# A change to a kernel

A Trainium2 kernel in raw Bass. Each change is traced through the code before it is run; then its result is given, and at the end why.

## The inputs

From the reference program:

~~~python
D_MODEL = 1024
BATCH = 1
SEQ = 1024
DEPTH = 1
GRID_W = 64
CTX_LEN = 256
HEAD_DIM = 64
DIFF_HEADS = 4
DIFF_V_DIM = 2 * HEAD_DIM
GQA_HEADS = 8
GQA_KV_HEADS = 2
MIX_WIDTH = DIFF_HEADS * DIFF_V_DIM + GQA_HEADS * HEAD_DIM
IN_SIZES = (DIFF_HEADS * 2 * HEAD_DIM, DIFF_HEADS * 2 * HEAD_DIM, DIFF_HEADS * DIFF_V_DIM,
            GQA_HEADS * HEAD_DIM, GQA_KV_HEADS * HEAD_DIM, GQA_KV_HEADS * HEAD_DIM)
IN_WIDTH = sum(IN_SIZES)
ROPE_THETA = 10000.0
Q_BLOCK = 128
N_EXPERTS = 64
N_GROUPS = 8
TOPK_GROUPS = 4
TOP_K = 8
EXPERT_DIM = 256
SHARED_DIM = 256
ROUTED_SCALE = 2.5
EXPERT_BLOCK = 256
N_MOD = 6
EPS = 1e-6
kernel_name = "hybrid_diffattn_gqa_moe_dit_block"
_drawn_inputs = setup_inputs
def setup_inputs(seed: int = 0) -> dict:
    key = jax.random.key(seed)
    ks = jax.random.split(key, 32)
    f32 = jnp.float32
    def nrm(k, shape, scale):
        return jax.random.normal(k, shape, f32) * scale
    def gain(k, shape):
        return 1.0 + 0.1 * jax.random.normal(k, shape, f32)
    L, D = DEPTH, D_MODEL
    return {
        "x": nrm(ks[0], (BATCH, SEQ, D), 1.0),
        "c": nrm(ks[1], (BATCH, D), 1.0),
        "ctx": nrm(ks[2], (BATCH, CTX_LEN, D), 1.0),
        "c_ctx": nrm(ks[3], (D,), 1.0),
        "w_mod": nrm(ks[4], (L, D, N_MOD * D), D ** -0.5),
        "b_mod": nrm(ks[5], (L, N_MOD * D), 0.02),
        "g_pre_mix": gain(ks[6], (L, D)),
        "g_post_mix": gain(ks[7], (L, D)),
        "w_in": nrm(ks[8], (L, D, IN_WIDTH), D ** -0.5),
        "q_norm_g": gain(ks[9], (L, HEAD_DIM)),
        "k_norm_g": gain(ks[10], (L, HEAD_DIM)),
        "lambda_q1": nrm(ks[11], (L, HEAD_DIM), 0.1),
        "lambda_k1": nrm(ks[12], (L, HEAD_DIM), 0.1),
        "lambda_q2": nrm(ks[13], (L, HEAD_DIM), 0.1),
        "lambda_k2": nrm(ks[14], (L, HEAD_DIM), 0.1),
        "subln_g": gain(ks[15], (L, DIFF_V_DIM)),
        "w_out": nrm(ks[16], (L, MIX_WIDTH, D), MIX_WIDTH ** -0.5),
        "g_pre_ffn": gain(ks[17], (L, D)),
        "g_post_ffn": gain(ks[18], (L, D)),
        "w_router": nrm(ks[19], (L, D, N_EXPERTS), D ** -0.5),
        "router_bias": nrm(ks[20], (L, N_EXPERTS), 0.01),
        "w_exp_gate": nrm(ks[21], (L, N_EXPERTS, D, EXPERT_DIM), D ** -0.5),
        "w_exp_up": nrm(ks[22], (L, N_EXPERTS, D, EXPERT_DIM), D ** -0.5),
        "w_exp_down": nrm(ks[23], (L, N_EXPERTS, EXPERT_DIM, D), EXPERT_DIM ** -0.5),
        "w_sh_gate": nrm(ks[24], (L, D, SHARED_DIM), D ** -0.5),
        "w_sh_up": nrm(ks[25], (L, D, SHARED_DIM), D ** -0.5),
        "w_sh_down": nrm(ks[26], (L, SHARED_DIM, D), SHARED_DIM ** -0.5),
    }
def setup_inputs(seed=0):
    import zlib
    import numpy as np
    out = dict(_drawn_inputs(seed))
    spreads = {}
    factors = {}
    for name, (base, spread) in spreads.items():
        noise = np.random.default_rng([zlib.crc32(name.encode()), seed]).standard_normal(out[name].shape)
        drawn = base * np.exp(spread * noise) if base else spread * noise
        out[name] = __import__('jax').numpy.asarray(drawn.astype(out[name].dtype))
    for name, factor in factors.items():
        out[name] = (out[name] * factor).astype(out[name].dtype)
    return out
~~~

## The kernel

This version passes the check below. Parts that the changes do not touch are left out, as marked.

~~~python
import math
from contextlib import ExitStack
import numpy as np
import concourse.bass as bass
from concourse import mybir
F32 = mybir.dt.float32
F32R = mybir.dt.float32r
BF16 = mybir.dt.bfloat16
I32 = mybir.dt.int32
U32 = mybir.dt.uint32
ALU = mybir.AluOpType
ACT = mybir.ActivationFunctionType
AX = mybir.AxisListType
P = 128
D = 1024
KD = D // P
SEQ, CTX = 1024, 256
NT, NC = SEQ // P, CTX // P
# ... lines 19 to 37 left out
WS = 5
# ... lines 39 to 41 left out
LAG = 3
# ... lines 43 to 48 left out
    def at(self, name, shape, dt, offset):
        return self.nc.alloc_sbuf_tensor_at(name, shape, dt, offset=self.base + offset)
    def pb(self, st, name, shape, dt=F32):
        return st.enter_context(self.nc.psum_tensor(name, shape, dt))
    def sem(self, st, name):
        return st.enter_context(self.nc.semaphore(name))
# ... lines 55 to 63 left out
def front(b, a, ident, rows, nlam, mhalf, vv, q_d, k_d):
# ... lines 65 to 79 left out
    LAG = 2
    GROUPS = [(range(2, 6), 256), (range(6, 10), 768), (range(0, 2), 0)]
    XSLOT = {t: s for s, t in enumerate((2, 3, 4, 5, 6, 7))}
    XSLOT.update({8: 0, 9: 1, 0: 2, 1: 3})
    XORDER = (2, 3, 4, 5, 6, 7, 8, 9, 0, 1)
    def stored(u, j):
        return sum(32 if CH[units[turned[i]][0]][2] == "q" else 64 for i in range(u, j, 2))
# ... lines 87 to 97 left out
    for n in range(NU + LAG):
# ... lines 99 to 101 left out
        if n - LAG in turned:
            turns.append(("qk", n - LAG))
    turn_no = {what: i for i, what in enumerate(turns)}
# ... lines 105 to 107 left out
    with ExitStack() as ph:
# ... lines 109 to 184 left out
        def n_turned(n):
            return sum(1 for m in turned if m < n)
        def n_normed(n):
            return sum(1 for m in normed if m < n)
        @block.gpsimd
        def _(pool):
# ... lines 191 to 199 left out
            for i, t in enumerate(XORDER):
# ... lines 201 to 214 left out
        def _(sp):
# ... lines 216 to 232 left out
            def store(n):
# ... lines 234 to 238 left out
                for part, st in enumerate((sH, sL)):
# ... lines 240 to 264 left out
            for n in range(NU + LAG):
# ... lines 266 to 273 left out
                if n - LAG in turned:
                    store(n - LAG)
# ... lines 276 to 285 left out
        def _(act):
# ... lines 287 to 290 left out
            for j, v in enumerate(("lambda_q1", "lambda_k1", "lambda_q2", "lambda_k2")):
# ... lines 292 to 302 left out
            def w_high(c, k):
# ... lines 304 to 311 left out
                act.activation(wH[:, m % WR, 0:w], raw[:, m % RAW, 0:w], ACT.Copy).then_inc(s_wh, 1)
# ... lines 313 to 321 left out
            def turned_high(n):
# ... lines 323 to 328 left out
                act.activation(sH[:, j % 2, 0:pairs], psT[:, i % 2, 0:pairs * P].rearrange("p (j n) -> p j n", n=P), ACT.Copy,
                               scale=SCALE if kind == "q" else 1.0).then_inc(s_Th, 1)
            def out_chunk(n):
# ... lines 332 to 336 left out
                if kind == "v":
                    act.wait_ge(s_T, turn_no["h", 2, KD - 1] + 1)
                    act.activation(vv[:, t, 0:512], psC[:, n % 4], ACT.Copy).then_inc(s_che, 1)
# ... lines 340 to 343 left out
                if kind == "kv":
                    act.wait_ge(s_T, turn_no["h", 2, KD - 1] + 1)
                    act.activation(vv[:, t, 512:640], psC[:, n % 4, w:w + P], ACT.Copy)
                act.activation(qk[:, n % 2, 0:w], psC[:, n % 4, 0:w], ACT.Copy).then_inc(s_che, 1)
# ... lines 348 to 360 left out
            for n in range(NU + LAG):
# ... lines 362 to 378 left out
                if n - LAG in turned:
                    turned_high(n - LAG)
                if n in SPREADS and LATER[SPREADS[n]][0] == B2:
# ... lines 382 to 384 left out
                    act.activation(rows[:, r, half * MC:(half + 1) * MC], psB[:], ACT.Copy).then_inc(s_row, 1)
# ... lines 386 to 391 left out
        def _(dve):
# ... lines 393 to 503 left out
            for n in range(NU + LAG):
# ... lines 505 to 522 left out
                if n - LAG in turned:
                    turned_low(n - LAG)
# ... lines 525 to 539 left out
        def _(pe):
# ... lines 541 to 546 left out
            def t_h(g, k):
# ... lines 548 to 552 left out
                for e, t in enumerate(tiles):
# ... lines 554 to 576 left out
            for n in range(NU + LAG):
                if n < NU:
# ... lines 579 to 583 left out
                    for k in range(KD):
# ... lines 585 to 589 left out
                        for i, (H, W) in enumerate(((hH, wH), (hL, wH), (hH, wL))):
# ... lines 591 to 598 left out
                if n - LAG in turned:
                    t_qk(n - LAG)
# ... lines 601 to 614 left out
def attention(b, a, ident, rows, nlam, mhalf, moe, wa, vv, q_d, k_d, o_d, rows_d, slot_d, y2_d):
    nc = b.nc
    mask, total, before, ones, first_row, token = moe
# ... lines 618 to 627 left out
    first = [sum(n_rows(v) for v in range(u)) for u in range(NU + 1)]
    n_diff = [sum(1 for v in range(u) if units[v][0] == "d") for u in range(NU + 1)]
    n_mix = [sum(4 for v in range(u) if units[v][0] == "d") for u in range(NU + 1)]
# ... lines 631 to 639 left out
        at = (r % 2) * 512 + (r // 2) * P if units[u][0] == "d" else r * P
# ... lines 641 to 657 left out
    n_mixp = [sum(len(mixes(v, True)) for v in range(u)) for u in range(NU + 1)]
    n_mixd = [sum(len(mixes(v, False)) for v in range(u)) for u in range(NU + 1)]
    with ExitStack() as ph:
# ... lines 661 to 705 left out
        S = psS[:].rearrange("p b n -> p (b n)")
# ... lines 707 to 740 left out
        def _(pool):
            def load_k(hd):
                pool.dma_start(k2[:, hd], k_d[hd].rearrange("e d n -> (e d) n")).then_inc(s_k[hd // 2], 16)
            def load_q(u):
# ... lines 745 to 748 left out
                for part, dst in enumerate((qh, ql)):
# ... lines 750 to 785 left out
        def _(act):
# ... lines 787 to 805 left out
            def out_p(u, kt):
# ... lines 807 to 810 left out
                act.activation(pd[:, g % KEEP], pT(u, kt), ACT.Copy).then_inc(s_ev, 1)
            def out_o(u):
# ... lines 813 to 815 left out
                act.activation(oT[:], psO[:], ACT.Copy).then_inc(s_oT, 1)
# ... lines 817 to 905 left out
        def _(pe):
# ... lines 907 to 934 left out
            def pv(u, kt):
# ... lines 936 to 941 left out
                    pe.wait_ge(s_of, u)
                if kind == "d":
                    nc.tensor.matmul(psO[:], vv[:, kt, p * DIFF_V:(p + 1) * DIFF_V], pd[:, g % KEEP],
                                     start=(kt == 0), stop=(kt == KT_N - 1)).then_inc(s_pv, 1)
                else:
                    for half, k in enumerate((kt - 1, kt)):
                        last = nc.tensor.matmul(psO[half * HD:(half + 1) * HD], vv[:, k, 512 + p * HD:512 + (p + 1) * HD],
                                                pd[:, (u * KT_N + k) % KEEP], start=(k < 2), stop=(k >= KT_N - 2))
                    last.then_inc(s_pv, 2)
            def back(u):
                pe.wait_ge(s_oT, u + 1)
                for j in range(4):
                    if units[u][0] == "d":
                        last = nc.tensor.transpose(psO[:, j * P:(j + 1) * P], oT[:, j * P:(j + 1) * P], ident[:])
                    else:
                        pe.wait_ge(s_id, 1)
                        last = nc.tensor.matmul(psO[:, j * HD:(j + 1) * HD], oT[:, j * P:(j + 1) * P], id2[:], start=True, stop=True)
                last.then_inc(s_ob, 1)
            for r in range(n_rows(0)):
                qk(0, r)
            qk(1, 0)
            qk(1, 1)
            LAG = 3
            for u in range(NU):
                at = rows_at(u)
                for kt in range(KT_N):
                    tr(u, kt)
                    if kt == 1 and u >= 1:
                        back(u - 1)
                    if kt >= LAG:
                        pv(u, kt - LAG)
                    if kt in at:
                        qk(u + 1, at[kt])
                for kt in range(KT_N - LAG, KT_N):
                    if u + 2 < NU:
                        if kt == KT_N - LAG:
                            qk(u + 2, 0)
                        if kt == KT_N - 1:
                            qk(u + 2, 1)
                    pv(u, kt)
            back(NU - 1)
def place(pool, slot_d, p8, token, s_slots, t):
    for k in range(TOPK):
        pool.indirect_dma_start(slot_d, bass.IndirectOffsetOnAxis(ap=p8[:, t % 2, k:k + 1], axis=0), token[:, t:t + 1], None,
                                bounds_check=E * SEQ).then_inc(s_slots[t % 2], 16)
def load_expert(eng, a, ring, s_w, n, parts=range(3)):
    u, s = n % WS, s_w[n % WS]
    gu = ring[:, u, 0:4096].rearrange("p (k n) -> p k n", k=KD)
    for part in parts:
        if part == 0:
            eng.dma_start(gu[:, :, 0:FE], a["w_exp_gate"][0, n].rearrange("(p k) n -> p k n", k=KD)).then_inc(s, 16)
        if part == 1:
            eng.dma_start(gu[:, :, FE:], a["w_exp_up"][0, n].rearrange("(p k) n -> p k n", k=KD)).then_inc(s, 16)
        if part == 2:
            eng.dma_start(ring[:, u, 4096:6144].rearrange("p (k n) -> p k n", k=2),
                          a["w_exp_down"][0, n].rearrange("(k p) n -> p k n", p=P)).then_inc(s, 16)
def tail(b, a, ident, rows, mhalf, moe, wa, p8, s_slots, s_w, o_d, x1_d, h2_d, y_d, slot_d, rows_d, out):
    nc = b.nc
    mask, total, before, ones, first_row, token = moe
    NA = wa.shape[1]
    NM = (E - 1) // WS
    G = TABLE // P
    NS = KD // 2
    RING = 8
    K = 1024
    with ExitStack() as ph:
        wH = b.at("w_out_high", [P, KD, D], F32R, 16 * K)
        wL = b.at("w_out_low", [P, KD, D], F32R, 48 * K)
        wb = b.at("w_out_rest", [P, KD - NA, D], F32, 80 * K)
        ot = b.at("o_in", [P, D], F32, 128 * K)
        xr = b.at("x_in", [P, D], F32, 132 * K)
        oH = b.at("oT_high", [P, KD, P], F32R, 136 * K)
        oL = b.at("oT_low", [P, KD, P], F32R, 140 * K)
        x1 = b.at("x1_row", [P, D], F32, 144 * K)
        h2 = b.at("h2_row", [P, D], F32, 148 * K)
        w_g = b.at("w_shared_gu", [P, KD, 2 * FE], F32, 152 * K)
        w_d = b.at("w_shared_down", [P, 2, D], F32, 168 * K)
        hT = b.at("h2T", [P, 4, KD, P], F32, 176 * K)
# ... lines 1020 to 1026 stand in the diff
        junk = b.at("square_junk", [P, D], BF16, 12 * K)
        w_r = b.at("w_router_sb", [P, KD, E], F32, 14 * K)
        small = 203 * K + 512
        bias = b.at("router_bias_row", [P, E], F32, small)
        rw = b.at("router_work", [P, 6, E], F32, small + 256)
        r8 = b.at("router_small", [P, 6, 8], F32, small + 1792)
        ms = b.at("mean_squares", [P, 2, 8], F32, small + 1984)
        part = b.at("block_numbers", [P, G], F32, small + 2048)
        step_row = b.at("ring_steps", [P, NM], F32, small + 2080)
        tw = b.at("table_work", [P, 4, E], F32, 9 * K)
        one = b.at("ones_row", [P, E], F32, 10 * K)
        onesb = b.at("ones_bf", [P, P], BF16, 10 * K + 256)
        ci = b.at("count_int", [P, E], I32, 10 * K + 512)
        wide = b.at("block_work", [P, 2, G, E], F32, 10 * K + 768)
        col = b.at("columns", [P, 8, G], F32, 11 * K + 768)
        cl = b.at("block_columns", [P, 3, G], F32, 11 * K + 832)
        xg = [b.at(f"gathered{u}", [P, D + E], F32, u * 4352) for u in range(2)]
        misc = 8704
        ir = b.at("e_index_ring", [P, RING], U32, misc)
        gi = [b.at(f"e_gather_index{u}", [P, 1], U32, misc + 32 + 32 * u) for u in range(2)]
        si = [b.at(f"e_target_index{u}", [P, 1], U32, misc + 96 + 32 * u) for u in range(2)]
        wt = [b.at(f"e_weight{u}", [P, 1], F32, misc + 160 + 32 * u) for u in range(2)]
        xH = b.at("gatheredT_high", [P, KD, P], F32R, 9 * K)
        tab = b.at("block_table", [1, 4, TABW], I32, 13 * K)
        eH = b.at("w_gate_up_high", [P, KD, 2 * FE], F32R, 16 * K)
        eL = b.at("w_gate_up_low", [P, KD, 2 * FE], F32R, 32 * K)
        dh = b.at("w_down_high", [P, 2, D], F32R, 48 * K)
        dl = b.at("w_down_low", [P, 2, D], F32R, 56 * K)
        xL = b.at("gatheredT_low", [P, KD, P], F32R, 64 * K)
        ye = [b.at(f"e_y{u}", [P, D], F32, (68 + 4 * u) * K) for u in range(2)]
        gae = b.at("e_gate_a", [P, FE], F32, 76 * K)
        gbe = b.at("e_gate_b", [P, FE], F32, 77 * K)
        aH = b.at("e_actT_high", [P, 2, P], F32R, 78 * K)
        aL = b.at("e_actT_low", [P, 2, P], F32R, 79 * K)
        ring = b.at("w_experts", [P, WS, 6144], F32, 80 * K)
        xtA = b.at("x1_tiles", [P, 6, D], F32, 176 * K)
        xtB = b.at("x1_tiles_last", [P, 2, D], F32, 80 * K)
        g2 = b.at("gain_row", [P, D], F32, 88 * K)
        yB = b.at("y_tiles_last", [P, 2, D], F32, 92 * K)
        yA = b.at("y_tiles", [P, 6, D], F32, 104 * K)
        yo = b.at("y_tiles_odd", [P, NT, D], F32, 128 * K)
        fj = b.at("f_square", [P, 2, D], BF16, 160 * K)
        fm = b.at("f_mean", [P, 3, NT], F32, 164 * K)
        psT = b.pb(ph, "ps_t", [P, 2, 512])
        psY = b.pb(ph, "ps_y", [P, 2, 512])
        psD = b.pb(ph, "ps_d", [P, 2, 512])
        psR = b.pb(ph, "ps_r", [P, 512])
        psG = b.pb(ph, "ps_g", [P, 512])
        S = {n: b.sem(ph, "r_" + n) for n in (
            "weights", "rest", "wH", "wL", "T", "Te", "oL", "proj", "sqP", "rs1", "x1", "sqX", "rs2", "h2", "logit", "expR", "gu",
            "silu", "act", "down", "yout", "routed", "rows", "dve", "pool")}
        s_o = b.sem(ph, "o_loaded")
# ... lines 1079 to 1085 stand in the diff
        s_tab = b.sem(ph, "t_ready")
        X = {n: b.sem(ph, "e_" + n) for n in (
            "xT", "xH", "xL", "wH", "wL", "wused", "gu", "silu", "act", "aTp", "aH", "dh", "dl",
            "dn", "y", "weight", "rows", "target", "landed", "carry", "zeroed", "ended")}
        s_scat = [b.sem(ph, f"e_scattered{u}") for u in range(2)]
        s_gather = [b.sem(ph, f"e_gathered{u}") for u in range(2)]
        s_index = [b.sem(ph, f"e_index_loaded{u}") for u in range(2)]
        s_sum = b.sem(ph, "f_sum")
        s_sq = b.sem(ph, "f_sq")
        s_rs = b.sem(ph, "f_rs")
        s_out = b.sem(ph, "f_out")
        s_st = b.sem(ph, "f_stored")
        block = ph.enter_context(nc.Block())
        NW = 5
        LAST = NT + LAG + 1
        used = [(E - u + WS - 1) // WS * 48 for u in range(WS)]
        s_odd = [(s_o, NT * 16), (s_xr, NT * 16), (s_w[2], used[2]), (s_w[3], used[3])]
        turns = [("o", 0, 0), ("o", 0, 1)]
        for t in range(LAST + 1):
            if 1 <= t <= NT:
                turns += [("h", t - 1, 0), ("h", t - 1, 1)]
            if t + 1 < NT:
                turns += [("o", t + 1, 0), ("o", t + 1, 1)]
            if 0 <= t - 2 - LAG < NT:
                turns += [("a", t - 2 - LAG, 0)]
            if 2 <= t <= NT + 1:
                turns += [("r", t - 2, 0)]
        turn_no = {what: i for i, what in enumerate(turns)}
        copied = [w for w in turns if w[0] != "r"]
# ... lines 1115 to 1120 stand in the diff
        def read(eng, c, at, hi):
            return eng.value_load(tab[0:1, c, ds(at, 1)], min_val=0, max_val=hi)
        def blocks(eng, body):
            count = eng.value_load(tab[0:1, 3, E:E + 1], min_val=1, max_val=NBLK // 2)
            with eng.Fori(0, count) as i:
                for u in range(2):
                    body(i, i * 2 + u, u)
            return count
        def y_tile(t):
            return yA[:, t] if t < 6 else yB[:, t - 6]
        def x1_tile(t):
            return xtA[:, t] if t < 6 else xtB[:, t - 6]
        @block.sync
        def _(sp):
            def load_o(t):
                sp.dma_start(ot[:], o_d[t * P:(t + 1) * P, :]).then_inc(s_o, 16)
            def load_x(t):
                sp.dma_start(xr[:], a["tokens"][CTX + t * P:CTX + (t + 1) * P, :]).then_inc(s_xr, 16)
            def landed(n):
                sp.wait_ge(s_w[n % WS], (n // WS + 1) * 48)
                sp.sem_inc(X["landed"], 1)
            def finished(n):
                done = read(sp, 3, n, NBLK)
                sp.wait_ge(X["dn"], done * 2 + 1)
            load_o(0)
            sp.dma_start(wb[:], a["w_out"][0, NA * P:, :].rearrange("(k p) n -> p k n", p=P)).then_inc(S["rest"], 16)
            load_x(0)
            sp.dma_start(w_r[:], a["w_router"][0].rearrange("(p k) n -> p k n", k=KD)).then_inc(S["weights"], 16)
            sp.dma_start(bias[:], a["router_bias"].broadcast_to([P, E])).then_inc(S["weights"], 16)
            sp.dma_start(w_g[:, :, 0:FE], a["w_sh_gate"][0].rearrange("(p k) n -> p k n", k=KD)).then_inc(S["weights"], 16)
            sp.dma_start(w_g[:, :, FE:], a["w_sh_up"][0].rearrange("(p k) n -> p k n", k=KD)).then_inc(S["weights"], 16)
            sp.dma_start(w_d[:], a["w_sh_down"][0].rearrange("(k p) n -> p k n", p=P)).then_inc(S["weights"], 16)
            sp.wait_ge(S["T"], turn_no["o", 0, 1] + 1)
            load_o(1)
            for t in range(LAST + 1):
                if t + 2 < NT:
                    sp.wait_ge(S["T"], turn_no["o", t + 1, 1] + 1)
                    load_o(t + 2)
                if 2 <= t <= NT + 1:
                    sp.wait_ge(S["routed"], t - 1)
                    sp.dma_start(h2_d[(t - 2) * P:(t - 1) * P, D:D + E], ew[:, t - 2]).then_inc(S["rest"], 16)
                if t < NT:
                    sp.wait_ge(S["x1"], t + 1)
                    sp.dma_start(x1_d[t * P:(t + 1) * P, :], x1[:]).then_inc(s_x1s, 16)
                    if t + 1 < NT:
                        load_x(t + 1)
                    sp.wait_ge(S["h2"], t + 1)
                    sp.dma_start(h2_d[t * P:(t + 1) * P, 0:D], h2[:]).then_inc(s_h2s, 16)
                if t in AHEAD_OF:
                    if t == 1:
                        sp.wait_ge(S["wL"], len(CHUNKS))
                    load_expert(sp, a, ring, s_w, *AHEAD_OF[t])
                if t == NT:
                    sp.dma_start(part[:], a["k_part"]).then_inc(s_cst, 16)
                    sp.dma_start(step_row[:], a["k_steps"].broadcast_to([P, NM])).then_inc(s_cst, 16)
                    landed(0)
                    landed(1)
                if t == NT + 1:
# ... lines 1179 to 1191 stand in the diff
            sp.wait_ge(s_tab, 1)
            for n in range(WS, E):
                finished(n - WS)
                load_expert(sp, a, ring, s_w, n)
                landed(n - 1)
            finished(E - WS)
            sp.dma_start(xtA[:], x1_d[0:6 * P, :].rearrange("(t p) n -> p t n", p=P)).then_inc(s_w[4], 16)
            landed(E - 1)
            finished(E - WS + 1)
            sp.dma_start(xtB[:], x1_d[6 * P:, :].rearrange("(t p) n -> p t n", p=P)).then_inc(s_w[0], 16)
            sp.dma_start(g2[:], rows_d[:, G2 * D:(G2 + 1) * D].broadcast_to([P, D])).then_inc(s_w[0], 16)
            finished(E - WS + 2)
            sp.wait_ge(X["ended"], 1)
            for h in range(3):
                sp.dma_start(yA[:, 2 * h:2 * h + 2], y_d[0][2 * h * P:(2 * h + 2) * P, :].rearrange("(t p) n -> p t n", p=P)).then_inc(s_w[1], 16)
            sp.dma_start(yB[:], y_d[0][6 * P:NT * P, :].rearrange("(t p) n -> p t n", p=P)).then_inc(s_w[1], 16)
            sp.wait_ge(X["ended"], 2)
            for h in range(4):
                sp.dma_start(yo[:, 2 * h:2 * h + 2], y_d[1][2 * h * P:(2 * h + 2) * P, :].rearrange("(t p) n -> p t n", p=P)).then_inc(s_odd[h][0], 16)
            for t in range(NT):
                sp.wait_ge(s_out, t + 1)
                sp.dma_start(out[0, t * P:(t + 1) * P, :], y_tile(t)).then_inc(s_st, 16)
            sp.wait_ge(s_st, NT * 16)
        @block.gpsimd
        def _(pool):
            def rstd1(t):
                m = ms[:, t % 2]
                pool.wait_ge(S["sqP"], 2 * t + 2)
                nc.gpsimd.tensor_tensor(m[:, 2:3], m[:, 0:1], m[:, 1:2], ALU.add).then_inc(S["pool"], 1)
                pool.wait_ge(S["pool"], 3 * t + 1)
                nc.gpsimd.tensor_tensor(m[:, 3:4], m[:, 2:3], mhalf[:, 16:17], ALU.add).then_inc(S["pool"], 1)
                pool.wait_ge(S["pool"], 3 * t + 2)
                nc.gpsimd.tensor_tensor(m[:, 4:5], m[:, 3:4], mhalf[:, 0:1], ALU.pow).then_inc(S["rs1"], 1)
            def rstd2(t):
                m = ms[:, t % 2]
                pool.wait_ge(S["sqX"], t + 1)
                nc.gpsimd.tensor_tensor(m[:, 6:7], m[:, 5:6], mhalf[:, 16:17], ALU.add).then_inc(S["pool"], 1)
                pool.wait_ge(S["pool"], 3 * t + 3)
                nc.gpsimd.tensor_tensor(m[:, 7:8], m[:, 6:7], mhalf[:, 0:1], ALU.pow).then_inc(S["rs2"], 1)
            def index(n, u):
                row = read(pool, 1, n, E * SEQ)
                pool.sem_inc(X["carry"], 1)
                pool.dma_start(ir[:, ds(n & (RING - 1), 1)], slot_d[ds(row, P), :]).then_inc(s_index[u], 16)
            def gather(n, turn, u, first=False):
                pool.wait_ge(s_index[u], turn * 16 + 16)
                if not first:
                    pool.wait_ge(X["xT"], n * 2 - 2)
                    pool.wait_ge(X["weight"], n - 1)
                pool.sem_inc(X["carry"], 1)
                nc.gpsimd.tensor_copy(gi[u][:], ir[:, ds(n & (RING - 1), 1)]).then_inc(X["rows"], 1)
                pool.wait_ge(X["rows"], n + 1)
                pool.sem_inc(X["carry"], 1)
                pool.indirect_dma_start(xg[u][:], None, h2_d, bass.IndirectOffsetOnAxis(ap=gi[u][:, 0:1], axis=0),
                                        bounds_check=SEQ - 1, oob_is_err=False).then_inc(s_gather[u], 16)
            def body(i, n, u):
                gather(n + 4, i + 2, u)
                index(n + 6, u)
                pool.wait_ge(s_scat[u], i * 16 + 16)
                pool.sem_inc(X["carry"], 1)
                nc.gpsimd.tensor_copy(si[u][:], ir[:, ds(n & (RING - 1), 1)]).then_inc(X["target"], 1)
                pool.wait_ge(X["target"], n + 1)
                pool.wait_ge(X["y"], n * 2 + 4)
                pool.sem_inc(X["carry"], 1)
                pool.indirect_dma_start(y_d[u], bass.IndirectOffsetOnAxis(ap=si[u][:, 0:1], axis=0), ye[u][:], None,
                                        bounds_check=SEQ + P - 1, compute_op=ALU.add).then_inc(s_scat[u], 16)
            for u in range(2):
                pool.dma_start(y_d[u][SEQ:SEQ + P, :], a["k_zeros"][0:P, :]).then_inc(s_scat[u], 16)
            for t in range(NT + 2):
                if t < NT:
                    rstd1(t)
                    rstd2(t)
                if t == NT:
                    pool.wait_ge(S["h2"], NT)
                    for what in xg:
                        nc.gpsimd.memset(what[:], 0.0).then_inc(X["zeroed"], 1)
                if t >= 2:
                    pool.wait_ge(S["rows"], t - 1)
                    place(pool, slot_d, p8, token, s_slots, t - 2)
            pool.wait_ge(s_tab, 1)
            for u in range(2):
                pool.wait_ge(s_slots[u], NT // 2 * TOPK * 16)
            index(0, 0)
            index(1, 1)
            pool.wait_ge(X["zeroed"], 2)
            pool.wait_ge(s_h2s, NT * 16)
            pool.wait_ge(S["rest"], (NT + 1) * 16)
            gather(0, 0, 0, True)
            gather(1, 0, 1, True)
            for n in range(2, 6):
                if n >= 4:
                    pool.wait_ge(s_index[n % 2], n // 2 * 16)
# ... lines 1283 to 1289 stand in the diff
                pool.sem_inc(X["ended"], 1)
            for u in range(2):
                pool.wait_ge(s_gather[u], count * 16 + 32)
                pool.wait_ge(s_index[u], count * 16 + 48)
            for t in range(NT):
                pool.wait_ge(s_sq, t + 1)
                nc.gpsimd.tensor_tensor(fm[:, 1, t:t + 1], fm[:, 0, t:t + 1], mhalf[:, 16:17], ALU.add).then_inc(s_rs, 1)
                pool.wait_ge(s_rs, 2 * t + 1)
                nc.gpsimd.tensor_tensor(fm[:, 2, t:t + 1], fm[:, 1, t:t + 1], mhalf[:, 0:1], ALU.pow).then_inc(s_rs, 1)
        @block.scalar
        def _(act):
            def high(i):
                h, k = CHUNKS[i]
                if k >= NA:
                    act.wait_ge(S["rest"], 16)
                act.activation(wH[:, k:k + 2, h * 512:(h + 1) * 512], raw_of(h, k), ACT.Copy).then_inc(S["wH"], 1)
            def out_T(what, dst, w=4):
                n = turn_no[what]
                act.wait_ge(S["T"], n + 1)
                act.activation(dst, psT[:, n % 2, 0:w * P].rearrange("p (k n) -> p k n", n=P), ACT.Copy).then_inc(S["Te"], 1)
            def out_o(t):
                for g in range(2):
                    if t >= 1:
                        act.wait_ge(S["proj"], 2 * t)
                    out_T(("o", t, g), oH[:, 4 * g:4 * g + 4])
            def out_h(t):
                for g in range(2):
                    if t >= 4:
                        act.wait_ge(S["gu"], t - 3)
                    out_T(("h", t, g), hT[:, t % 4, 4 * g:4 * g + 4])
            def squares(t, h):
                act.wait_ge(S["proj"], 2 * t + h + 1)
                act.activation(junk[:, h * 512:(h + 1) * 512], psY[:, h], ACT.Square, scale=D ** -0.5,
                               accum_out=ms[:, t % 2, h:h + 1]).then_inc(S["sqP"], 1)
            def square_x(t):
                act.wait_ge(S["sqP"], 2 * t + 2)
                act.wait_ge(S["x1"], t + 1)
                act.activation(junk[:], x1[:], ACT.Square, scale=D ** -0.5, accum_out=ms[:, t % 2, 5:6]).then_inc(S["sqX"], 1)
                act.wait_ge(S["sqX"], t + 1)
            def exp_router(t):
                act.wait_ge(S["logit"], t + 1)
                act.activation(sc[:], psR[:, 0:E], ACT.Exp, scale=-1.0).then_inc(S["expR"], 1)
            def shared_silu(t):
# ... lines 1333 to 1343 stand in the diff
                act.wait_ge(X["landed"], read(act, 0, n, E - 1) + 1)
                for j in js:
                    if not head and j < NS - 1:
                        act.wait_ge(X["wused"], n * (NS - 1) + (j + 2 - NS))
                    if not head and j == NS - 1:
                        act.wait_ge(X["gu"], n)
                    act.activation(eH[:, 2 * j:2 * j + 2].rearrange("p k n -> p (k n)"),
                                   ring[:, ds(slot, 1), 1024 * j:1024 * j + 1024].rearrange("p o n -> p (o n)"),
                                   ACT.Copy).then_inc(X["wH"], 1)
            def x_high(n, head=False):
                for g in range(2):
                    act.wait_ge(X["xT"], n * 2 + (g + 1))
                    if not head:
                        act.wait_ge(X["gu"], n)
                    act.activation(xH[:, 4 * g:4 * g + 4], psY[:, g].rearrange("p (k n) -> p k n", n=P), ACT.Copy).then_inc(X["xH"], 1)
            def silu(n):
                act.wait_ge(X["gu"], n + 1)
                act.activation(gbe[:], psR[:, 0:FE], ACT.Silu).then_inc(X["silu"], 1)
            def a_high(n):
                act.wait_ge(X["aTp"], n + 1)
                act.activation(aH[:], psG[:, 0:2 * P].rearrange("p (k n) -> p k n", n=P), ACT.Copy).then_inc(X["aH"], 1)
            def down_high(n, slot):
                act.wait_ge(X["dn"], n * 2 + 1)
                act.activation(dh[:].rearrange("p k n -> p (k n)"), ring[:, ds(slot, 1), 4096:6144].rearrange("p o n -> p (o n)"),
                               ACT.Copy).then_inc(X["dh"], 1)
            def body(i, n, u):
                a_high(n)
                down_high(n, slot_of(n))
                slot = slot_of(n + 2)
                w_high(n + 2, slot, range(0, NS - 1))
                silu(n + 1)
                x_high(n + 2)
                w_high(n + 2, slot, range(NS - 1, NS))
                act.wait_ge(s_scat[u], i * 16 + 16)
                for h in range(2):
                    act.wait_ge(X["dn"], n * 2 + (2 + h))
                    act.activation(ye[u][:, h * 512:(h + 1) * 512], psD[:, h], ACT.Copy).then_inc(X["y"], 1)
            high(0)
            high(1)
            out_o(0)
            for i in range(2, len(CHUNKS)):
                high(i)
            for t in range(LAST + 1):
                s = t - 2 - LAG
                if 2 <= t <= NT + 1:
                    exp_router(t - 2)
                if 0 <= s < NT:
                    shared_silu(s)
                if t < NT:
                    squares(t, 0)
                if 1 <= t <= NT:
                    out_h(t - 1)
                if t + 1 < NT:
                    out_o(t + 1)
                if t == LAST:
                    x_high(0, True)
                if 0 <= s < NT:
                    out_T(("a", s, 0), aT[:], 2)
                if t < NT:
                    squares(t, 1)
                if 0 <= s < NT:
                    y_out(s)
                if t < NT:
                    square_x(t)
                if t == LAST - 2:
                    act.wait_ge(s_tab, 1)
                    w_high(0, slot_of(0), range(NS), True)
            act.sem_inc(X["y"], 2)
            slot = slot_of(1)
            w_high(1, slot, range(0, NS - 1))
            silu(0)
            x_high(1)
            w_high(1, slot, range(NS - 1, NS))
            blocks(act, body)
            for t in range(NT):
                act.wait_ge(s_sum, t + 1)
                if t >= 2:
                    act.wait_ge(s_sq, t - 1)
                act.activation(fj[:, t % 2], y_tile(t), ACT.Square, scale=D ** -0.5, accum_out=fm[:, 0, t:t + 1]).then_inc(s_sq, 1)
        @block.vector
        def _(dve):
            step = chain(dve, S["dve"])
            def low(i):
                h, k = CHUNKS[i]
                dve.wait_ge(S["wH"], i + 1)
                nc.vector.tensor_tensor(wL[:, k:k + 2, h * 512:(h + 1) * 512], raw_of(h, k),
                                        wH[:, k:k + 2, h * 512:(h + 1) * 512].bitcast(F32), ALU.subtract).then_inc(S["wL"], 1)
            def low_o(t):
                for g in range(2):
                    dve.wait_ge(S["Te"], copy_no["o", t, g] + 1)
                    nc.vector.tensor_tensor(oL[:, 4 * g:4 * g + 4], psT[:, turn_no["o", t, g] % 2].rearrange("p (k n) -> p k n", n=P),
                                            oH[:, 4 * g:4 * g + 4].bitcast(F32), ALU.subtract).then_inc(S["oL"], 1)
            def residual(t):
                m = ms[:, t % 2]
                dve.wait_ge(s_xr, (t + 1) * 16)
                dve.wait_ge(S["rs1"], t + 1)
                if t >= 1:
                    dve.wait_ge(S["h2"], t)
                    dve.wait_ge(s_x1s, t * 16)
                    dve.wait_ge(S["sqX"], t)
                step(nc.vector.scalar_tensor_tensor(x1[:], psY[:].rearrange("p b n -> p (b n)"), m[:, 4:5], rows[:, G1], ALU.mult, ALU.mult))
                nc.vector.tensor_tensor(x1[:], x1[:], xr[:], ALU.add).then_inc(S["x1"], 1)
            def modulated(t):
                m = ms[:, t % 2]
                dve.wait_ge(S["rs2"], t + 1)
                dve.wait_ge(S["x1"], t + 1)
                if t >= 1:
                    dve.wait_ge(s_h2s, t * 16)
                    dve.wait_ge(S["T"], turn_no["h", t - 1, 1] + 1)
                by_row = lambda x: x.rearrange("p (q k) -> p q k", k=KD)
                H = h2[:].rearrange("p (k q) -> p q k", k=KD)
                step(nc.vector.scalar_tensor_tensor(H, by_row(x1[:]), m[:, 7:8], by_row(rows[:, A2]), ALU.mult, ALU.mult))
                nc.vector.tensor_tensor(H, H, by_row(rows[:, B2]), ALU.add).then_inc(S["h2"], 1)
            def shared_act(t):
                dve.wait_ge(S["silu"], t + 1)
                nc.vector.tensor_tensor(ga[:], gb[:], psG[:, FE:2 * FE], ALU.mult).then_inc(S["act"], 1)
            def route(t):
                s, sel, m, W = sc[:], rw[:, 0], rw[:, 1], rw[:, 2]
                dve.wait_ge(S["expR"], t + 1)
                step(nc.vector.tensor_scalar_add(s, s, 1.0))
                step(nc.vector.reciprocal(s, s))
                step(nc.vector.tensor_tensor(sel, s, bias[:], ALU.add))
                for g in range(NG):
                    ins = nc.vector.max(g8[:, g], sel[:, g * 8:(g + 1) * 8])
                step(ins)
                step(nc.vector.tensor_tensor(r8[:, 0], g8[:, :, 0], g8[:, :, 1], ALU.add))
                step(nc.vector.max(r8[:, 1], r8[:, 0]))
                step(nc.vector.memset(r8[:, 1, TOPG:8], -BIG))
                step(nc.vector.match_replace(r8[:, 2], r8[:, 1], r8[:, 0], BIG))
                step(nc.vector.tensor_scalar(r8[:, 3], r8[:, 2], BIG / 2, None, ALU.is_ge))
                step(nc.vector.tensor_scalar(r8[:, 4], r8[:, 3], -1.0, BIG, ALU.add, ALU.mult))
                v3 = lambda x: x.rearrange("p (g e) -> p g e", g=NG)
                gm = r8[:, 3].unsqueeze(2).broadcast_to([P, NG, 8])
                pen = r8[:, 4].unsqueeze(2).broadcast_to([P, NG, 8])
                step(nc.vector.tensor_tensor(v3(m), v3(sel), gm, ALU.mult))
                step(nc.vector.tensor_tensor(v3(m), v3(m), pen, ALU.add))
                step(nc.vector.max(r8[:, 5], m))
                step(nc.vector.match_replace(W, r8[:, 5], m, BIG))
                step(nc.vector.tensor_scalar(rw[:, 3], W, BIG / 2, None, ALU.is_ge))
                if t >= 1:
                    step(nc.vector.tensor_tensor(total[:, t % 2], total[:, 1 - t % 2], mask[:], ALU.add))
                else:
                    step(nc.vector.memset(total[:, 0], 0.0))
                nc.vector.tensor_copy(mask[:], rw[:, 3])
                step(nc.vector.tensor_tensor_reduce(out=W, in0=s, in1=rw[:, 3], scale=1.0, scalar=0.0, op0=ALU.mult,
                                                    op1=ALU.add, accum_out=r8[:, 1, 0:1]))
                step(nc.vector.reciprocal(r8[:, 1, 1:2], r8[:, 1, 0:1]))
                nc.vector.tensor_scalar(ew[:, t], W, r8[:, 1, 1:2], ROUTED_SCALE, ALU.mult, ALU.mult).then_inc(S["routed"], 1)
            def slots(t):
                dve.wait_ge(S["T"], turn_no["r", t, 0] + 1)
                R = psT[:, turn_no["r", t, 0] % 2, 0:E]
                step(nc.vector.tensor_tensor(rw[:, 4], R, first_row[:], ALU.add))
                step(nc.vector.tensor_tensor(rw[:, 5], rw[:, 4], rw[:, 3], ALU.mult))
                step(nc.vector.max(r8[:, 5], rw[:, 5]))
# ... lines 1498 to 1537 left out
            def w_low(n, slot, js):
                for j in js:
                    dve.wait_ge(X["wH"], n * NS + (j + 1))
                    nc.vector.tensor_tensor(eL[:, 2 * j:2 * j + 2].rearrange("p k n -> p (k n)"),
                                            ring[:, ds(slot, 1), 1024 * j:1024 * j + 1024].rearrange("p o n -> p (o n)"),
# ... lines 1543 to 1561 left out
            def down_low(n, slot):
                dve.wait_ge(X["dh"], n + 1)
                nc.vector.tensor_tensor(dl[:].rearrange("p k n -> p (k n)"), ring[:, ds(slot, 1), 4096:6144].rearrange("p o n -> p (o n)"),
# ... lines 1565 to 1580 left out
            for t in range(LAST + 1):
                s = t - 2 - LAG
# ... lines 1583 to 1586 left out
                if t + 1 < NT:
                    dve.wait_ge(S["proj"], 2 * t + 2)
# ... lines 1589 to 1614 left out
            def joined(t):
                if t == 0:
                    dve.wait_ge(s_w[1], used[1] + 64)
# ... lines 1618 to 1623 left out
            dve.wait_ge(s_w[0], used[0] + 32)
            dve.wait_ge(s_w[4], used[4] + 16)
# ... lines 1626 to 1632 left out
        def _(pe):
# ... lines 1634 to 1657 left out
            def proj(t, h):
# ... lines 1659 to 1661 left out
                for k in range(KD):
# ... lines 1663 to 1665 left out
                    for j, (A, W) in enumerate(((oH, wH[:, k, cols]), (oH, wL[:, k, cols]), (oL, wH[:, k, cols]))):
                        last = nc.tensor.matmul(psY[:, h], A[:, k], W, start=(k + j == 0), stop=(k == KD - 1 and j == 2))
                last.then_inc(S["proj"], 1)
# ... lines 1669 to 1690 left out
            def shared_down(t):
                pe.wait_ge(S["Te"], copy_no["a", t, 0] + 1)
                if t >= 1:
                    pe.wait_ge(S["yout"], 2 * t)
                for h in range(2):
                    for k in range(2):
                        last = nc.tensor.matmul(psD[:, h], aT[:, k], w_d[:, k, h * 512:(h + 1) * 512], start=(k == 0), stop=(k == 1))
# ... lines 1698 to 1738 left out
            def down(n):
                pe.wait_ge(X["dl"], n + 1)
                pe.wait_ge(X["y"], n * 2 + 2)
                for h in range(2):
                    for j, (A, W) in enumerate(((aH, dh), (aH, dl), (aL, dh))):
                        for k in range(2):
                            last = nc.tensor.matmul(psD[:, h], A[:, k], W[:, k, h * 512:(h + 1) * 512],
# ... lines 1746 to 1758 left out
            for t in range(LAST + 1):
                s = t - 2 - LAG
                if t < NT:
                    proj(t, 0)
                if 1 <= t <= NT:
                    turn_h(t - 1)
                if t < NT:
                    proj(t, 1)
# ... lines 1767 to 1791 left out
def program(nc, a, out):
# ... lines 1793 to 1798 left out
    y_d = [nc.dram_tensor(f"y_scratch{u}", [SEQ + P, D], F32).ap() for u in range(2)]
    rows_d = nc.dram_tensor("rows_scratch", [1, 4 * D], F32).ap()
    slot_d = nc.dram_tensor("slot_scratch", [E * SEQ + 2 * P, 1], U32).ap()
    with ExitStack() as top:
# ... lines 1803 to 1810 left out
        s_w = [b.sem(top, f"e_weights_loaded{u}") for u in range(WS)]
        b.base = nc.sbuf_base
        with ExitStack() as kv:
# ... lines 1814 to 1816 left out
            K = 1024
# ... lines 1818 to 1820 left out
            attention(b, a, ident, rows, nlam, mhalf, moe, wa, vv, q_d, k_d, o_d, rows_d, slot_d, y_d[1])
            tail(b, a, ident, rows, mhalf, moe, wa, p8, s_slots, s_w, o_d, x1_d, h2_d, y_d, slot_d, rows_d, out)
# ... lines 1823 to 1859 left out
~~~

## The check

Each version is built for the chip and then run in the instruction-level simulator with its race detector on. The run must end, and the outputs must be finite and agree with the reference within bounds. A version can fail by a data race, a semaphore race, a deadlock, NaN or inf, wrong values, a read of memory that it has not written, or a refusal by the build. The simulator fills memory that was never written with NaN and refuses most reads of bytes that still belong to an earlier tile.

## Change 1, to the kernel above

~~~diff
--- before.py
+++ after.py
@@ -1020,7 +1020,7 @@
         aT = b.at("act_T", [P, 2, P], F32, 192 * K)
         ga = b.at("gate_a", [P, FE], F32, 193 * K)
         gb = b.at("gate_b", [P, FE], F32, 194 * K)
-        yb = b.at("y_shared", [P, D], F32, 195 * K)
+        yb = [b.at(f"y_shared{u}", [P, D], F32, at) for u, at in enumerate((195 * K, 72 * K))]
         ew = b.at("expert_weights", [P, NT, E], F32, 200 * K)
         sc = b.at("scores", [P, E], F32, 202 * K)
         g8 = b.at("group_top", [P, NG, 8], F32, 202 * K + 256)
@@ -1079,7 +1079,7 @@
         s_xr = b.sem(ph, "xr_loaded")
         s_x1s = b.sem(ph, "x1_stored")
         s_h2s = b.sem(ph, "h2_stored")
-        s_ys = b.sem(ph, "y_stored")
+        s_ys = [b.sem(ph, f"y_stored{u}") for u in range(2)]
         s_cst = b.sem(ph, "t_const")
         s_col = b.sem(ph, "t_cols")
         s_pe = b.sem(ph, "t_counts_then_rows")
@@ -1115,6 +1115,9 @@
         copy_no = {what: i for i, what in enumerate(copied)}
         CHUNKS = [(h, k) for h in range(2) for k in range(0, KD, 2)]
         AHEAD_OF = {1: (0, (0,)), 2: (0, (1,)), 3: (0, (2,)), 4: (1, (0,)), 5: (1, (1,)), 6: (1, (2,))}
+        BUFFER = [0, 0, 0, 1, 0, 1, 0, 1]
+        def stores(s, u):
+            return sum(16 for v in range(s) if BUFFER[v] == u)
         def raw_of(h, k):
             cols = slice(h * 512, (h + 1) * 512)
             return wa[:, k:k + 2, cols] if k < NA else wb[:, k - NA:k - NA + 2, cols]
@@ -1179,13 +1182,15 @@
                     sp.wait_ge(s_x1s, NT * 16)
                     sp.wait_ge(s_h2s, NT * 16)
                     sp.wait_ge(S["proj"], NT * 2)
-                    load_expert(sp, a, ring, s_w, 2)
                 if 0 <= t - 2 - LAG < NT:
                     s = t - 2 - LAG
                     sp.wait_ge(S["yout"], 2 * s + 2)
-                    sp.dma_start(y_d[0][s * P:(s + 1) * P, :], yb[:]).then_inc(s_ys, 16)
+                    sp.dma_start(y_d[0][s * P:(s + 1) * P, :], yb[BUFFER[s]][:]).then_inc(s_ys[BUFFER[s]], 16)
+                if NT + 1 <= t <= NT + 3:
+                    load_expert(sp, a, ring, s_w, 2, (t - NT - 1,))
             landed(2)
-            sp.wait_ge(s_ys, NT * 16)
+            for u in range(2):
+                sp.wait_ge(s_ys[u], stores(NT, u))
             for n in range(3, WS):
                 load_expert(sp, a, ring, s_w, n)
             landed(3)
@@ -1283,7 +1288,8 @@
                 index(n, n % 2)
             gather(2, 1, 0)
             gather(3, 1, 1)
-            pool.wait_ge(s_ys, NT * 16)
+            for u in range(2):
+                pool.wait_ge(s_ys[u], stores(NT, u))
             count = blocks(pool, body)
             for u in range(2):
                 pool.wait_ge(s_scat[u], count * 16 + 16)
@@ -1333,11 +1339,13 @@
                 act.wait_ge(S["gu"], t + 1)
                 act.activation(gb[:], psG[:, 0:FE], ACT.Silu).then_inc(S["silu"], 1)
             def y_out(t):
+                u = BUFFER[t]
+                act.wait_ge(S["proj"], 2 * min(t + 2 + LAG, NT))
+                if stores(t, u):
+                    act.wait_ge(s_ys[u], stores(t, u))
                 for h in range(2):
                     act.wait_ge(S["down"], 2 * t + h + 1)
-                    if t >= 1:
-                        act.wait_ge(s_ys, t * 16)
-                    act.activation(yb[:, h * 512:(h + 1) * 512], psD[:, h], ACT.Copy).then_inc(S["yout"], 1)
+                    act.activation(yb[u][:, h * 512:(h + 1) * 512], psD[:, h], ACT.Copy).then_inc(S["yout"], 1)
             def slot_of(n):
                 return read(act, 2, n, WS - 1)
             def w_high(n, slot, js, head=False):
~~~

### Trace

1. The diff, in order.
 - `yb` becomes two tensors, at 195 KiB and 72 KiB, 4 KiB per partition each.
 - `s_ys` becomes two semaphores.
 - `BUFFER = [0, 0, 0, 1, 0, 1, 0, 1]` and `stores(s, u)` are new.
 - In sync, the load of expert 2 is split into one part per trip at t = 9, 10, 11, after that trip's y store. The store picks `yb[BUFFER[s]]` and its semaphore. The final wait covers both semaphores.
 - Pool waits for both semaphores before `blocks`.
 - In scalar, `y_out` gains a `proj` wait, and its store wait moves ahead of the half loop.

2. Counts. `LAG` in `tail` is the module's 3, so `LAST` = 8 + 3 + 1 = 12. Tile s is handled at t = s + 5, tile 0 at t = 5 and tile 7 at t = 12. Buffer 0 takes tiles 0, 1, 2, 4, 6, for 80. Buffer 1 takes tiles 3, 5, 7, for 48. These are `stores(NT, 0)` and `stores(NT, 1)`.

3. Can a count on `s_ys[u]` be filled by the wrong store? Tile 1 waits for 16, tile 2 for 32, tile 4 for 48, tile 6 for 64. On buffer 1, tile 5 waits for 16 and tile 7 for 32. Each is the full sum of earlier stores in that buffer. The next store in it cannot be issued until scalar has written the tile and `yout` reaches 2s + 2. No later increment mixes in, so the full multiple of 16 means those stores landed.

4. Does the new `proj` wait hang scalar? Tile 0 at t = 5 asks for 2 * min(5, 8) = 10. `squares(5, 1)`, earlier in that trip, has already waited for 12. Tile 3 at t = 8 asks for 16, and the last `proj(7, 1)` is issued by PE at t = 7. PE's t = 7 work does not need scalar's t = 8 output. It closes.

5. What lies at 72 to 76 KiB? `wL` starts at 48 KiB and is 8 * 1024 * 4 = 32 KiB, so it covers 48 to 80; the range is its k = 6 plane. It is read by `proj`. Tile 3 is the first use of `yb[1]`, and its wait for `proj` 16 follows every such matmul. `wL`'s DVE writes precede those matmuls. So the first write of `yb[1]` is ordered after `wL`.

6. The split load of expert 2. Slot 2 is 80 + 48 = 128 KiB to 152 KiB, over `ot`, `xr`, `oH`, `oL`, `x1`, `h2`. The waits on `s_x1s`, `s_h2s` and `proj` stay at t = 9, ahead of part 0, and `routed` 8 was waited for in the same trip. Parts 0 to 2 all precede `landed(2)`, which needs 48 on `s_w[2]`. Does the later load block scalar? Scalar's head `w_high(0, ...)` is for the first block, and `landed(0)`, `landed(1)` ran at t = 8. Sync's extra waits at t = 9 to 12 are on `yout`, which scalar supplies without `landed(2)`. No cycle shows.

7. The other tenant of 72 KiB: `ye = [b.at(f"e_y{u}", [P, D], F32, (68 + 4 * u) * K)`, so `ye[1]` is exactly 72 to 76 KiB. `eH`, `eL`, `dh`, `dl` end at 64, `xL` at 68, `ye[0]` at 72, and `gae` begins at 76. So only `ye[1]` shares bytes with `yb[1]`. Before the change `yb` lay at 195 KiB and shared nothing with `ye`.

8. The last use of `yb[1]` is tile 7: sync issues a DMA at t = 12 reading `yb[1]` with `s_ys[1]` rising to 48. Scalar then runs `act.sem_inc(X["y"], 2)`, `w_high(1, ...)`, `silu(0)`, `x_high(1)`, and the body. At n = 0 it writes `ye[0]`; at n = 1, u = 1 it writes `ye[1]` over the bytes that DMA reads. Is completion of the store ahead of that write?

9. Who waits for 48 on `s_ys[1]`? Scalar's own last wait is 32, in `y_out(7)`. The others are sync, after `landed(2)`, and pool, before `blocks`. Any order must come through what those two do afterwards.

10. Through pool: after its wait come `gather(4)`, `index(6)`, then the target copy and scatter. Scalar at n = 1 (i = 0) needs `s_scat[1]` at 0 * 16 + 16 = 16, which is met by the zero-fill DMA issued at pool's start. `x_high(3)` needs `xT` at 7 and then 8, the transposes of block 3. `gather(3, 1, 1)` stands before pool's `s_ys` wait. So blocks 0 to 3 are all gathered without it.

11. Through sync: after its wait come `load_expert` 3 and 4 and `landed(3)`. Scalar at n = 1 runs `w_high(3, ...)`, which waits for `landed` at `read(act, 0, n, E - 1) + 1`. That is 4 or more only if block 3 belongs to expert 3 or beyond. With 1024 * 8 selections over 64 experts the mean is 128 rows, exactly one block of 128, so an expert above 128 takes two. Block 3 then belongs to expert 2 or lower and `landed` at 3 suffices, which `landed(2)` supplies from `s_w[2]` alone, before the `s_ys` wait. Only when experts 0 to 2 fill no more than one block each does the wait order it, and that is the less common draw.

12. Through PE and DVE: `dn` at 2 + 2 = 4 comes from `down(1)`, which needs `dl` of block 1 and `y` at 4, given by scalar's inc of 2 and the two writes at n = 0. Parts of the PE and DVE bodies are left out, yet none of them can name the old `s_ys`, and block 4's gather is the first product of pool's wait. Nothing printed makes block 1's down projection need block 4.

13. The Trainium skill's DMA page states that only the full completion count of a DMA shows that its work is finished; having been issued orders nothing. No scalar path takes that count for tile 7's store, so the DMA's read and scalar's write of 72 to 76 KiB stand unordered.

14. Weighing. Semaphore counts, the `wL` reuse and the expert 2 load close. The tile 7 store from `yb[1]` against the first `ye[1]` write has no ordering unless the block table makes block 3 belong to expert 3 or later. The forecast is a data race there, with some chance that the routing or a line left out orders it.

Verdict before the run: it fails with a data race (chance of passing: 27 in 100).

### Result

The version failed with a data race.

~~~text
RaceCondition: Single-core race (core 0)
WRITE(e_y1_8797) without proper synchronization with prior op READ(y_shared1_8761) that updates y_stored1 to 48, but this WRITE only waited on y_stored1 >= 32. The prior op is SDMA packets on HWDGE queue of SP (qSPDynamicHW) engines 0,1,2,3,4,5,6,7,8,9,10,11,12,13,14,15 (#271 on engine 0).
Prior Instruction I-8925 :  SP DMACopy wait:S[r_yout]>=16 out=[dt.float32@y_scratch0_set+917504:[[1024, 128], [1, 1024]]] in=[dt.float32@y_shared1_8761_set:[[1024, 128], [1, 1024]]] queue=qSPDynamicHW mode=Copy oob_is_err=True cce_op=AluOpType.bypass single_packet=False ant_dge_precooked=True  update:S[y_stored1]+=16
Current Instruction I-11438 : ACT Activation wait:S[e_dn]>=R[Activation_tmp_11435] out=[dt.float32@e_y1_8797_set:[[1024, 128], [1, 512]]] in=[dt.float32@ps_d_set:[[1024, 128], [1, 512]], 0, 1, 0] func=ActivationFunctionType.Copy  update:S[e_y]++1
~~~

## Trying a fix

Steps 8 and 9 found it: I-8925 is tile 7's store from `yb[1]`, raising `s_ys[1]` to 48; I-11438 is scalar's first `ye[1]` write, covered only by `y_out(7)`'s 32. Scalar must take 48 itself; before `blocks(act, body)`, one wait serves all its blocks.

~~~diff
--- before.py
+++ after.py
@@ -1423,4 +1423,5 @@
             x_high(1)
             w_high(1, slot, range(NS - 1, NS))
+            act.wait_ge(s_ys[1], stores(NT, 1))
             blocks(act, body)
             for t in range(NT):
~~~

The wait asks for all 48 of `s_ys[1]`, so every read of `yb[1]` has landed before any `ye[1]` write. It cannot hang: sync issues tile 7's store after `yout` 16, which `y_out(7)` has already given, and the loads of expert 2 before it wait for nothing later. No other printed tenant of 72 to 76 KiB is written after that store. What remains is a second fault in left-out lines, which looks unlikely. Chance of passing: 92 in 100.

The patched version passed the check.

The pass confirms, in the simulator only since the patched version was not run on a chip, that the wait orders tile 7's store ahead of scalar's `ye[1]` writes. It cures the fault and keeps the second buffer and the split load. It also holds scalar's `body` at n = 0, which writes `ye[0]` and not `ye[1]`; a wait in `body` before the `ye[u]` writes would spare part of that overlap, but would be repeated each trip.

## Why change 1 failed

A compute engine's write over bytes that an earlier DMA reads must be ordered after that DMA's completion, as by its full completion count, waited for by the writer itself or passed to it through a chain of waits. The Trainium skill's DMA page gives the count its meaning. Before the change `yb` lay at `195 * K`, off `ye`, so scalar needed no such wait.

A chip can be harmed: a late store could send `ye` values to `y_d[0]`. It was not run on a chip; scalar goes through all of `body` at n = 0 between `y_out(7)` and that write, so the store would have to be still reading by then.

The trace in hindsight. The trace's forecast was right. Steps 7 to 9 decided it: the shared bytes, the last store from `yb[1]`, and who waits for its count. The message confirms the counts and the pair in conflict; the address comes from the code. Step 11 rests on the block table, whose lines are left out, and calls the ordered case the less common draw, which is a guess; step 12 rests on left-out PE and DVE lines. The failing run settles both doubts for its own inputs: the checker found no order reaching the write. The patched version passed with scalar's own wait, so it no longer depends on the block table there.

To carry over. When a second buffer is placed over bytes that a later phase reuses, check that the engine writing there next waits, itself or through a proven chain, for the full count of the buffer's last DMA and not only the count its own last refill needed.
